# A change to a kernel

A Trainium2 kernel in Tile. Each change is traced through the code before it is run; then its result is given, and at the end why.

## The inputs

From the reference program:

~~~python
D_MODEL = 1024
BATCH = 1
SEQ = 1024
DEPTH = 1
DEC_BATCH = 1
DEC_SEQ = 1024
PAST_LEN = 128
HEAD_DIM = 64
A_HEADS = 8
A_KV = 2
B_HEADS = 8
B_KV = 2
A_WIDTH = A_HEADS * HEAD_DIM
B_WIDTH = B_HEADS * HEAD_DIM
WINDOW = 128
BLOCK = 128
N_META = 16
GRID_W = 64
ROPE_THETA = 10000.0
LN_EPS = 1e-5
RMS_EPS = 1e-6
NEG_INF = -1e30
ALPHA = (2.0 * DEPTH) ** 0.25
BETA = (8.0 * DEPTH) ** -0.25
IN_SPLITS = (A_HEADS * HEAD_DIM, A_KV * HEAD_DIM, A_KV * HEAD_DIM, A_WIDTH,
             B_HEADS * HEAD_DIM, B_KV * HEAD_DIM, B_KV * HEAD_DIM, B_WIDTH,
             D_MODEL, D_MODEL)
D_IN = sum(IN_SPLITS)
kernel_name = "hybrid_window_axial_gqa_encoder"
_drawn_inputs = setup_inputs
def setup_inputs(seed: int = 0) -> dict:
    key = jax.random.key(seed)
    ks = jax.random.split(key, 13)
    f32 = jnp.float32
    return {
        "x_prompt": jax.random.normal(ks[0], (BATCH, SEQ, D_MODEL), f32),
        "x_sample": jax.random.normal(ks[1], (DEC_BATCH, DEC_SEQ, D_MODEL), f32),
        "meta_tokens": jax.random.normal(ks[2], (N_META, D_MODEL), f32),
        "w_in": jax.random.normal(ks[3], (DEPTH, D_MODEL, D_IN), f32) * D_MODEL ** -0.5,
        "attn_a_sink": jax.random.normal(ks[4], (DEPTH, A_HEADS), f32) * 0.5,
        "q_norm_b": 1.0 + 0.02 * jax.random.normal(ks[5], (DEPTH, HEAD_DIM), f32),
        "k_norm_b": 1.0 + 0.02 * jax.random.normal(ks[6], (DEPTH, HEAD_DIM), f32),
        "w_branch_a": jax.random.normal(ks[7], (DEPTH, A_WIDTH, D_MODEL), f32) * (A_WIDTH ** -0.5 * BETA),
        "w_branch_b": jax.random.normal(ks[8], (DEPTH, B_WIDTH, D_MODEL), f32) * (B_WIDTH ** -0.5 * BETA),
        "w_out": jax.random.normal(ks[9], (DEPTH, D_MODEL, D_MODEL), f32) * (D_MODEL ** -0.5 * BETA),
        "ln_gain": 1.0 + 0.02 * jax.random.normal(ks[10], (DEPTH, D_MODEL), f32),
        "ln_bias": 0.02 * jax.random.normal(ks[11], (DEPTH, D_MODEL), f32),
    }
def setup_inputs(seed=0):
    import zlib
    import numpy as np
    out = dict(_drawn_inputs(seed))
    spreads = {}
    factors = {'meta_tokens': 8.0,
     'w_in': 4.794,
     'attn_a_sink': 8.0,
     'q_norm_b': 8.0,
     'k_norm_b': 8.0,
     'w_branch_a': 5.43,
     'w_branch_b': 8.0,
     'w_out': 4.8,
     'ln_gain': 2.919,
     'ln_bias': 2.83}
    for name, (base, spread) in spreads.items():
        noise = np.random.default_rng([zlib.crc32(name.encode()), seed]).standard_normal(out[name].shape)
        drawn = base * np.exp(spread * noise) if base else spread * noise
        out[name] = __import__('jax').numpy.asarray(drawn.astype(out[name].dtype))
    for name, factor in factors.items():
        out[name] = (out[name] * factor).astype(out[name].dtype)
    return out
~~~

## The kernel

This version passes the check below. Parts that the changes do not touch are left out, as marked.

~~~python
from contextlib import ExitStack
import heapq
import math
import re
from types import SimpleNamespace
import numpy as np
import concourse.bass as bass
from concourse import mybir
from concourse._compat import with_exitstack
F32 = mybir.dt.float32
F32R = mybir.dt.float32r
BF16 = mybir.dt.bfloat16
# ... lines 13 to 15 left out
AX = mybir.AxisListType
PSUM = bass.MemoryType.PSUM
DRAM = bass.MemoryType.DRAM
P = 128
D = 1024
S = 1024
NT = S // P
KT = D // P
HD = 64
NH = 8
# ... lines 26 to 36 stand in the diff
    "act": {"pe": 0.28, "act": 0.13, "dve": 0.15, "pool": 0.18, "dma": 0.18},
    "dve": {"pe": 0.26, "act": 0.13, "dve": 0.13, "pool": 0.16, "dma": 0.15},
    "pool": {"pe": 0.15, "act": 0.08, "dve": 0.09, "pool": 0.1, "dma": 0.15},
}
# ... lines 41 to 55 stand in the diff
COL = {"qa": 0, "ka": 512, "za": 768, "qb": 1280, "kb": 1792, "zb": 2048, "ga": 2560, "gb": 3584}
def constants():
    def table(pos, dim):
        inv = (np.float32(10000.0) ** (-np.arange(0, dim, 2, dtype=np.float32) / np.float32(dim))).astype(np.float32)
        ang = pos.astype(np.float32)[:, None] * inv[None]
        return np.cos(ang), np.sin(ang)
    def ta(pos):
        c, s = table(pos, 64)
        return np.stack([np.concatenate([c, c], 1), np.concatenate([-s, s], 1)], 1)
    def tb(row, col):
        cr, sr = table(row, 32)
        cc, sc = table(col, 32)
        return np.stack([np.concatenate([cr, cr, cc, cc], 1), np.concatenate([-sr, sr, -sc, sc], 1)], 1)
    tok = np.arange(S)
    meta = np.arange(NM)
    tiles = lambda t: np.ascontiguousarray(t.reshape(NT, P, 2, HD).transpose(1, 0, 2, 3)).astype(np.float32)
    c = {}
    c["rope_a"] = tiles(ta(tok + NM))
    c["rope_b"] = tiles(tb(tok // 64, tok % 64))
    c["rope_ma"] = ta(meta).astype(np.float32)
    c["rope_mb"] = tb(meta - NM, meta - NM).astype(np.float32)
# ... lines 77 to 89 stand in the diff
    def __init__(self, buf, shape, dims, box, steps=()):
        self.buf, self.shape, self.dims, self.box, self.steps = buf, tuple(shape), dims, box, steps
    def _with(self, shape, dims, box, *step):
        return View(self.buf, shape, dims, box, self.steps + (step,))
    def __getitem__(self, idx):
        full = idx if isinstance(idx, tuple) else (idx,)
        full += (slice(None),) * (len(self.shape) - len(full))
        shape, dims, box = [], [], list(self.box)
        for i, n, r in zip(full, self.shape, self.dims):
            one = not isinstance(i, slice)
            l, h, _ = (i, i + 1, 1) if one else i.indices(n)
            if r is not None:
                box[r] = (box[r][0] + l, box[r][0] + h)
            if not one:
                shape.append(h - l)
                dims.append(r)
        return self._with(shape, dims, box, "__getitem__", (idx,), {})
    def rearrange(self, pattern, **sizes):
        left, right = (re.findall(r"\([^)]*\)|\S+", side) for side in pattern.split("->"))
        size, dim = dict(sizes), {}
        for group, n, r in zip(left, self.shape, self.dims):
            names = group.strip("()").split()
            known = [size[k] for k in names if k in size]
            for k in names:
                size.setdefault(k, n // math.prod(known))
                dim[k] = r if len(names) == 1 else None
        groups = [g.strip("()").split() for g in right]
        return self._with([math.prod(size[k] for k in g) for g in groups],
                          [dim[g[0]] if len(g) == 1 else None for g in groups], self.box, "rearrange", (pattern,), sizes)
    def bitcast(self, dtype):
        return self._with(self.shape, self.dims, self.box, "bitcast", (dtype,), {})
    def unsqueeze(self, i):
        put = lambda t, v: (*t[:i], v, *t[i:])
        return self._with(put(self.shape, 1), put(self.dims, None), self.box, "unsqueeze", (i,), {})
    def to_broadcast(self, shape):
        return self._with(shape, [None] * len(shape), self.box, "to_broadcast", (shape,), {})
# ... lines 126 to 132 left out
        self.make, self.space, self.real, self.uses, self.before, self.ring = make, space, None, [], (), None
# ... lines 134 to 140 left out
        self.plan, self.real, self.id = plan, real, name
    def __getattr__(self, name):
        return lambda *a, **k: self.plan.record(self, name, a, k)
class Plan:
    def __init__(self, nc):
        self.ops, self.rings, self.key = [], {}, 0.0
        self.engines = [Engine(self, e, n) for e, n in
                        ((nc.tensor, "pe"), (nc.scalar, "act"), (nc.vector, "dve"), (nc.gpsimd, "pool"), (nc.sync, "dma"))]
        self.free = {e.id: 0.0 for e in self.engines}
        self.bus, self.tables = 0.0, None
    def tile(self, pool, shape, dtype, tag=None, name=None, bufs=1, space="sbuf"):
        name = name or tag
        buf = Buf(lambda: pool.tile(shape, dtype, name=name, **({"tag": tag, "bufs": bufs} if tag else {})), space)
        if tag is None:
            buf.real = buf.make()
        else:
            ring = buf.ring = self.rings.setdefault((id(pool), tag), [])
            buf.tag = tag
            ring.append(buf)
            for o in ring[-1 - bufs:-bufs]:
                o.over = True
            buf.before = [u[0] for o in ring[-1 - bufs:-bufs] + ring[-2 - bufs:-1 - bufs] for u in o.uses]
        return View(buf, shape, range(len(shape)), [(0, n) for n in shape])
    def record(self, eng, name, a, k):
# ... lines 165 to 170 left out
        for v in views:
            assert not v.buf.over, "the slot of a tile is given away before its last use"
            w = any(v is o for o in outs)
            bank = v.buf.space == "psum"
# ... lines 175 to 203 left out
    def issue(self):
# ... lines 205 to 217 left out
        for _ in self.ops:
            t, e = min((self.free[e] if ready[e] else max(self.free[e], wait[e][0][0]), e)
                       for e in self.free if ready[e] or wait[e])
            while wait[e] and wait[e][0][0] <= t:
# ... lines 222 to 247 left out
def encoder(ctx, tc, d, out):
# ... lines 249 to 251 left out
    dma = nc.sync.dma_start
    act = nc.scalar.activation
    tt = nc.vector.tensor_tensor
    ptt = nc.gpsimd.tensor_tensor
    mm = nc.tensor.matmul
    def pool(name, bufs, stack=ctx, space="sbuf", **k):
# ... lines 258 to 263 left out
    dram = pool("scratch", 1, space="dram")
    wp = pool("w", 1)
    xp = pool("x", 2)
# ... lines 267 to 271 left out
    ysc = [[dram.tile([P, 4, P], F32, name=f"ysc{b}_{i}") for i in range(2 * NT)] for b in range(2)]
# ... lines 273 to 276 left out
    def bank(tag, bufs, n=512):
        return ps_b.tile([P, n], F32, tag=tag, bufs=bufs)
    def rsqrt_steps(pool, x, n, rows, tag):
        y = pool.tile([P, n], F32, tag=tag + "y", name=tag + "y")[:rows]
        a = pool.tile([P, n], F32, tag=tag + "a", name=tag + "a")[:rows]
        ts, stt = nc.vector.tensor_scalar, nc.vector.scalar_tensor_tensor
# ... lines 283 to 303 left out
    def weight(pool, src, kt, tag, sub=None):
        cols = src.shape[1]
        hi = pool.tile([P, kt, cols], F32R, tag=tag + "h")
        lo = pool.tile([P, kt, cols], F32R, tag=tag + "l")
# ... lines 308 to 313 left out
        return (hi, lo), [lambda k=k, o=o: piece(k, o) for o in range(0, cols, n) for k in range(kt)]
# ... lines 315 to 319 left out
    def x_tile():
        return [xp.tile([P, KT, P], F32R, tag="x" + e) for e in "hl"]
    def load_x(src, x=None, k0=0, sub=None):
        hi, lo = x = x or x_tile()
        for k in range(0, src.shape[1], 4):
            f = xp.tile([P, 4, P], F32, tag="xf", bufs=XF)
# ... lines 326 to 345 left out
    def rope(pool, b, src, tab, nh, rows, tags):
        t1, t2, o = (pool.tile([P, nh, HD], F32, tag=tag, name="rope_" + tag, bufs=n)[:rows] for tag, n in tags)
        C, Sn = tab
        tt(out=t1, in0=src, in1=C.unsqueeze(1).to_broadcast([rows, nh, HD]), op=ALU.mult)
        nb, w = (1, 32) if b == 0 else (2, 16)
        s4 = src.rearrange("p h (b s w) -> p h b s w", b=nb, s=2)
        o4 = t2.rearrange("p h (b s w) -> p h b s w", b=nb, s=2)
# ... lines 353 to 358 left out
        def finish(rstd=None):
            if rstd is None:
                ptt(out=o, in0=t1, in1=t2, op=ALU.add)
            else:
                tt(out=o, in0=t1, in1=rstd.unsqueeze(2).to_broadcast([rows, nh, HD]), op=ALU.mult)
            return o
        return finish
    def rms_steps(pool, src, nh, rows, tag):
        sq = pool.tile([P, nh, HD], F32, tag=tag + "s", name=tag + "sq", bufs=1)[:rows]
        act(sq, src, AF.Square)
        ms = pool.tile([P, nh], F32, tag=tag + "ms", name=tag + "ms")[:rows]
        rstd, steps = rsqrt_steps(pool, ms, nh, rows, tag)
        steps = [lambda: nc.vector.reduce_sum(out=ms, in_=sq, axis=AX.X),
                 lambda: nc.vector.tensor_scalar(out=ms, in0=ms, scalar1=1.0 / HD, scalar2=1e-6, op0=ALU.mult, op1=ALU.add)] + steps
# ... lines 373 to 375 left out
    def gates(x, i, c, w, bank_, pool_, tag=("sg", 2), later=None):
        pg = bank(*bank_)
        project(pg, x, w, KT, 0, 512)
        sg = pool_.tile([P, 512], F32, tag=tag[0], name="sg", bufs=tag[1])
        def store(src=sg):
            act(sg, src, AF.Sigmoid)
            dma(gsc[i][c], sg)
        if later is None:
            store(pg)
        else:
            act(sg, pg, AF.Copy)
            later.append(store)
    GATE = [COL[n] + h for h in (0, 512) for n in ("ga", "gb")]
    ac_ctx, first = ExitStack(), ExitStack()
    ac = pool("ac", 1, ac_ctx)
    ws = pool("ws", 1, first)
    wk = pool("wk1", 2, first)
    stage = lambda: wk.tile([P, 512], F32, tag="wf", bufs=WF1)
# ... lines 394 to 400 left out
    ident = load(const, "ident", [P, P], d["ident"])
    def rope_tile(b):
        return ac.tile([P, NT, 2, HD], F32, tag=f"rope{b}", bufs=1)
    def fold(o, src, g):
        rows, nt = src.shape[0], src.shape[1]
        ptt(out=o[:, :, 0], in0=src[:, :, 0], in1=g[:rows].unsqueeze(1).to_broadcast([rows, nt, HD]), op=ALU.mult)
        g4 = g[:rows].rearrange("p (b s w) -> p b s w", b=2, s=2)
        for t in range(nt):
            s4 = src[:, t, 1].rearrange("p (b s w) -> p b s w", b=2, s=2)
            o4 = o[:, t, 1].rearrange("p (b s w) -> p b s w", b=2, s=2)
            for s in range(2):
                ptt(out=o4[:, :, s], in0=s4[:, :, s], in1=g4[:, :, 1 - s], op=ALU.mult)
        return o
    gains = ac.tile([P, 2, HD], F32, name="gains")
    for i, n in enumerate(("qg", "kg")):
        dma(gains[:, i], d[n].to_broadcast([P, HD]))
    rope_a = rope_tile(0)
    dma(rope_a, d["rope_a"])
# ... lines 419 to 429 stand in the diff
        rstd, steps = rms_steps(wk, kps[1], NKV, rows, "rq")
        rotated = [rope(wk, b, kps[b], tabs[b], NKV, rows, (ROPE_TAGS, (("ra1", 1), ("ra2", 1), ("rao", 2)))[b]) for b in range(2)]
        act(vs[:, :, :, 0:64], vps, AF.Copy)
        tt(out=vs[:, :, :, 64:128], in0=vps, in1=vs[:, :, :, 0:64].bitcast(F32), op=ALU.subtract)
# ... lines 434 to 440 stand in the diff
        act(s1[up, :, 0], tr[up], AF.Copy)
        act(s1[up, :, 1], tr[dn], AF.Copy)
        act(s1[dn, :, 1], tr[dn], AF.Copy)
        tt(out=s1[dn, :, 0], in0=tr[up], in1=s1[up, :, 0].bitcast(F32), op=ALU.subtract)
        tt(out=s1[dn, :, 1], in0=tr[dn], in1=s1[dn, :, 1].bitcast(F32), op=ALU.subtract)
    def meta():
        xm = xp.tile([P, KT, NM], F32, tag="xf", name="xm", bufs=XF)
        dma(xm, d["metat"])
        rope_m = [load(ac, "rope_ma", [NM, 1, 2, HD], d["rope_ma"].unsqueeze(1)),
                  load(ac, "rope_mb", [NM, 1, 2, HD], d["rope_mb"].unsqueeze(1))]
        fold(rope_m[1], rope_m[1], gains[:, 1])
        xm_ = [wk.tile([P, KT, NM], F32R, tag="xm" + e, bufs=1) for e in "hl"]
        nc.vector.tensor_copy(xm_[0], xm)
        tt(out=xm_[1], in0=xm, in1=xm_[0].bitcast(F32), op=ALU.subtract)
        psm = misc()[:NM]
        project(psm, xm_, wkv, KT, 0, 512)
# ... lines 457 to 497 stand in the diff
    for i in range(2 * NT):
        g, t = i // NT, i % NT
        nx = x
        ps = misc()
        keep_x(x, i)
        project(ps, x, wkv, KT, 0, 512)
        if i + 1 < 2 * NT:
            nx = load_x(d["xt"][i + 1]) if i else x1
# ... lines 506 to 517 stand in the diff
        if i >= 2 * NT - 2:
            late.append(x)
        else:
            gates(x, i, 0, wg[0], ("pj", 1), wk)
        if i == 2:
            meta()
            attention_constants()
        if i == 4:
            w[0, 0] = load_weight(wp, w_in(COL["qa"]), KT, "w0")
        x = nx
    gates(late[0], 2 * NT - 2, 0, wg[0], ("pj", 1), wk)
    early = kept_x(0)
    gates(late[1], 2 * NT - 1, 0, wg[0], ("o", 1), wk)
    plan.issue()
    first.close()
# ... lines 533 to 562 stand in the diff
        ps = []
        def fetch():
            blk["x"] = early if (b, g, t) == (0, 0, 0) else kept_x(g * NT + t)
        def fill(which, i):
            if i == 0:
                ps.append(bank("o" if which and (b, g, t) == (0, 0, 0) else "pj", 1))
            xh, xl = blk["x"]
            wh, wl = w[b, which]
            mm(ps[-1], lhsT=xh[:, i], rhs=wh[:, i], start=i == 0, stop=False)
            mm(ps[-1], lhsT=xh[:, i], rhs=wl[:, i], start=False, stop=False)
            mm(ps[-1], lhsT=xl[:, i], rhs=wh[:, i], start=False, stop=i == KT - 1)
        def rotate():
            q3 = ps[0].rearrange("p (h e) -> p h e", h=NH)
            if b:
                blk["rstd"], blk["steps"] = rms_steps(wk, q3, NH, P, "rq")
            blk["rot"] = rope(wk, b, q3, (rqs[b][:, t, 0], rqs[b][:, t, 1]), NH, P, ROPE_TAGS)
        def rotated():
            blk["q"] = blk["rot"](blk.get("rstd")).rearrange("p h e -> p (h e)")
        def silu():
            z = blk["z"] = wk.tile([P, 512], F32, tag="z", name="z")
            act(z, ps[1], AF.Tanh, scale=0.5)
            nc.vector.scalar_tensor_tensor(out=z, in0=z, scalar=1.0, in1=ps[1], op0=ALU.add, op1=ALU.mult)
        at(t0 - 0.7 * ln, fetch, ("fetch", b))
        for k in range(KT):
            at(t0 + 0.5 + k * (ln * 0.7 - 0.5) / KT, lambda k=k: fill(0, k), ("fillq", b))
            at(t0 + ln + 0.2 + k * ln * 0.8 / KT, lambda k=k: fill(1, k), ("fillz", b))
        at(t0 + ln * 0.7 + 0.1, rotate, "rotate")
        if b:
            for i in range(13):
                at(t0 + ln * 0.7 + 1.0 + 0.35 * i, lambda i=i: blk["steps"][i](), ("rotated", b))
            at(t0 + ln * 0.7 + 6.0, rotated, ("rotated", b))
# ... lines 594 to 770 stand in the diff
    rqs = [rope_a, rope_bq]
    def weight_b(i, t0):
        c = COL[("qb", "zb")[i]]
        pieces = []
        def piece(k):
            if k == 0:
                w[1, i], pieces[:] = weight(wp, w_in(c), KT, f"w{i}", (None, ptt)[WSUB[i]])
# ... lines 778 to 789 stand in the diff
                if (b, g) == (0, 1) and t == NT - 2:
# ... lines 791 to 801 stand in the diff
        fn()
    plan.key = 1e6
    raw = []
    wg = [load_weight(wp, w_in(GATE[2 + i]), KT, f"w{i}", (None, ptt)[WSUB[2 + i]]) for i in range(2)]
    x = kept_x(0)
    for i in range(2 * NT):
        nx = kept_x(i + 1) if i + 1 < 2 * NT else None
        for c in range(2):
            if i <= GSPLIT:
                gates(x, i, 2 + c, wg[c], ("pj", 1), wk, (ROPE_TAGS + (("rqs", 1),))[2 * i + c], raw)
            else:
                gates(x, i, 2 + c, wg[c], ("st", 2), wk)
        x = nx
        if i == GSPLIT:
            plan.key = 2e6
            for store in raw:
                store()
            plan.issue()
            att.close()
# ... lines 821 to 826 stand in the diff
            wb = [u for u, _ in wb]
        if i > GSPLIT:
            for p in pieces[:2]:
                p()
            pieces = pieces[2:]
    for p in pieces:
        p()
    wo = [load_weight(wp, d["w_out"][:, c * 512:(c + 1) * 512], KT, f"w{c}") for c in range(2)]
    for t, n in zip(lnp, ("ln_gain", "ln_bias")):
        dma(t, d[n].to_broadcast([P, D]))
    def load_y(i):
        y = x_tile()
        for b in range(2):
            load_x(ysc[b][i], y, 4 * b)
        sg = wk.tile([P, 4, 512], F32, tag="sg")
        for c in range(4):
            dma(sg[:, c], gsc[i][c])
        return y, sg
    nxt = load_y(0)
    for i in range(2 * NT):
# ... lines 847 to 854 stand in the diff
        for c in range(4):
            tt(out=sg[:, c], in0=us[c], in1=sg[:, c], op=ALU.mult)
        if i + 1 < 2 * NT:
            nxt = load_y(i + 1)
        dma(xr, d["xtok"][i * P:(i + 1) * P])
# ... lines 860 to 866 stand in the diff
            tr = tr.rearrange("p (c q) -> p c q", c=4)
            act(mh[:, r], tr, AF.Copy)
            tt(out=ml[:, r], in0=tr, in1=mh[:, r].bitcast(F32), op=ALU.subtract)
        stats = wk.tile([P, 2, 6], F32, tag="stats")
        for c in range(2):
            pw = misc()
            project(pw, (mh, ml), wo[c], KT, 0, 512)
            xc = xr[:, c * 512:(c + 1) * 512]
            nc.vector.scalar_tensor_tensor(out=xc, in0=xc, scalar=ALPHA, in1=pw, op0=ALU.mult, op1=ALU.add)
# ... lines 876 to 878 left out
        nc.vector.tensor_scalar(out=mv[:, 1:2], in0=mv[:, 1:2], scalar1=1e-5, scalar2=None, op0=ALU.add)
        stt = nc.vector.scalar_tensor_tensor
        stt(out=xr, in0=xr, scalar=mv[:, 0:1], in1=lnp[0], op0=ALU.subtract, op1=ALU.mult)
        rstd = rsqrt(wk, mv[:, 1:2], 1, P, "ln")
        for c in range(2):
            cs = slice(c * 512, (c + 1) * 512)
            stt(out=xr[:, cs], in0=xr[:, cs], scalar=rstd, in1=lnp[1][:, cs], op0=ALU.mult, op1=ALU.add)
            dma(out[i // NT][0, (i % NT) * P:(i % NT + 1) * P, cs], xr[:, cs])
    plan.issue()
_OUTS = [((1, 1024, 1024), "float32"), ((1, 1024, 1024), "float32")]
def kernel(**inputs):
# ... lines 890 to 893 left out
    a = {n: np.asarray(v) for n, v in inputs.items()}
    xs = np.concatenate([a["x_prompt"][0], a["x_sample"][0]], 0)
    arrs = {
        "xt": xs.reshape(2 * NT, P, KT, P).transpose(0, 3, 2, 1),
        "xtok": xs,
        "metat": a["meta_tokens"].reshape(NM, KT, P).transpose(2, 1, 0),
        "w_in": a["w_in"][0],
        "wkv": np.concatenate([a["w_in"][0][:, c:c + 256] for c in (COL["ka"], COL["kb"])], 1),
        "sink": a["attn_a_sink"],
# ... lines 903 to 913 left out
    for name, v in arrs.items():
        v = np.ascontiguousarray(v)
        arrays[f"in_{name}_dram"] = v
        args[name] = nc.dram_tensor(f"in_{name}_dram", v.shape, _mybir.dt.from_np(v.dtype), kind="ExternalInput").ap()
    outs = []
    for i, (shape, dtype) in enumerate(_OUTS):
        dt = _mybir.dt.from_np(np.dtype(dtype))
        outs.append(nc.dram_tensor(f"out_{i}_dram", shape, dt, kind="ExternalOutput").ap())
# ... lines 922 to 925 left out
~~~

## The check

Each version is built for the chip and then run in the instruction-level simulator with its race detector on. The run must end, and the outputs must be finite and agree with the reference within bounds. A version can fail by a data race, a semaphore race, a deadlock, NaN or inf, wrong values, a read of memory that it has not written, or a refusal by the build. The simulator fills memory that was never written with NaN and refuses most reads of bytes that still belong to an earlier tile. Tile gives a tile its slot at its first write; tiles of one tag take their slots in the order in which the code first writes them, while other ready work may be reordered; a deadlock over slots is found when the kernel is built.

## Change 1, to the kernel above

~~~diff
--- before.py
+++ after.py
@@ -26,11 +26,8 @@
 NKV = 2
 G = 4
 NM = 16
-CK = 512
-NC = S // CK
-CT = CK // P
 XF = 3
-WF, WF1 = 3, 8
+WF1 = 8
 GSPLIT = 1
 DELAY = {
     "pe": {"pe": 0.0, "act": 0.2, "dve": 0.2, "pool": 0.22, "dma": 0.2},
@@ -41,15 +38,17 @@
 TABLES = {AF.Exp: "exp", AF.Tanh: "exp", AF.Sigmoid: "sigmoid"}
 TABLE_LOAD = 1.28
 DMA_ISSUE, DMA_START, DMA_DONE = 0.475, 1.1, 0.9
-PB = (4, 3, 3)
+PB = (7, 3, 3)
+KB = 5
+BC, BR = 348, 116
+NB = 3
 OFF = (3, 3)
 ROPE_TAGS = (("rq1", 1), ("rq2", 1), ("rqo", 2))
-EARLY = (3.7, 10.0)
-LEAD = 4.55
 WSUB = (0, 1, 1, 1)
-BOOST = {"rotate": 12, "silu": 12, ("fillq", 0): 2.3, ("fillz", 0): 0.4, ("max", 0): 1.8, ("maxima", 0): 1.8, ("shift", 1): -1.2,
-         ("scores", 0): 1.3, ("split_p", 1): -0.6, ("values", 0): -4.9, ("scale_z", 0): 4.1}
-POOL_SPLITS = ()
+BOOST = {"rotate": 12, "silu": 12}
+LN = (11.2, 18.0)
+AT = ({"queries": 15.0, "scores": 8.0, "head": 1.0, "exps": 2.0, "part": 2.5},
+      {"queries": 21.0, "scores": 6.0, "head": 4.0, "exps": 1.5, "part": 2.5})
 ALPHA = 2.0 ** 0.25
 SCALE = HD ** -0.5
 NEG = -1e30
@@ -77,13 +76,9 @@
     m = np.zeros((P, 400), np.float32)
     q = np.arange(P)[:, None]
     k = np.arange(P)[None, :]
-    m[:, 0:128] = np.where(k >= q, 0.0, NEG)
-    m[:, 256:384] = np.where(k <= q, 0.0, NEG)
+    m[:, 0:128] = np.where(k >= q, 0.0, -NEG)
+    m[:, 272:400] = np.where(k <= q, 0.0, -NEG)
     c["mask"] = m
-    c["delta"] = -np.eye(NH, dtype=np.float32)
-    o = np.zeros((10, NKV, CK), np.float32)
-    o[:8] = 1.0
-    c["ones"] = o
     c["ident"] = np.eye(P, dtype=np.float32)
     return c
 class View:
@@ -419,11 +414,10 @@
     rope_bk = rope_tile(1)
     dma(rope_bk, d["rope_b"])
     fold(rope_bk, rope_bk, gains[:, 1])
-    scratch = lambda name, shape: [[[dram.tile(shape, F32, name=f"{name}{b}{g}{c}") for c in range(NC)] for g in range(2)]
-                                   for b in range(2)]
-    kd1 = [[[dram.tile([P, NKV, S], F32, name=f"kd1a{g}")] for g in range(2)], scratch("kd1", [P, NKV, CK])[1]]
-    kd2 = scratch("kd2", [74, NKV, CK])
-    vd = scratch("vd", [P, CT, NKV, P])
+    scratch = lambda name, shape: [[dram.tile(shape, F32, name=f"{name}{b}{g}") for g in range(2)] for b in range(2)]
+    kd = scratch("kd", [P, NKV, S])
+    vd = scratch("vd", [S, NKV, P])
+    vmd = dram.tile([NM, 2, NKV, P], F32, name="vmd")
     def keys_values(ps, rows, tabs, s1, vs):
         kps = [ps[:, b * 256:b * 256 + 128].rearrange("p (v e) -> p v e", v=NKV) for b in range(2)]
         vps = ps.rearrange("p (b c) -> p b c", b=2)[:, :, 128:256].rearrange("p b (v e) -> p b v e", v=NKV)
@@ -434,7 +428,7 @@
         for step in steps:
             step()
         kd = [rotated[0](), rotated[1](rstd)]
-        tr = bank("tr", 2)[:, 0:2 * P].rearrange("p (b t) -> p b t", b=2)[:, :, :rows]
+        tr = bank("sx", 3)[:, 0:2 * P].rearrange("p (b t) -> p b t", b=2)[:, :, :rows]
         for b in range(2):
             nc.tensor.transpose(tr[:, b], kd[b].rearrange("p v e -> p (v e)"), ident[:rows, :rows])
         up, dn = slice(0, 64), slice(64, 128)
@@ -457,41 +451,17 @@
         s1 = wk.tile([P, 2, NKV, P], F32R, tag="s1")[:, :, :, :NM]
         sv = wk.tile([P, 2, NKV, P], F32R, tag="sv")[:NM]
         keys_values(psm, NM, [(r[:, 0, 0], r[:, 0, 1]) for r in rope_m], s1, sv)
-        for b in range(2):
-            (k1, k2), v = mk[b], vm[b]
-            for t in (k1, k2, v):
-                nc.vector.memset(t.bitcast(F32), 0.0)
-            nc.vector.memset(k2[64:72, :, 0:NM + 1].bitcast(F32), 1.0)
-            nc.vector.memset(k2[64:74, :, NM:NM + 1].bitcast(F32), 1.0)
-            nc.vector.tensor_copy(k1[:, :, 0:NM], s1[:, b].bitcast(F32))
-            nc.vector.tensor_copy(k2[0:64, :, 0:NM], s1[0:64, b].bitcast(F32))
-            for r in (0, 32):
-                nc.vector.tensor_copy(v[r:r + NM], sv[:, b].bitcast(F32))
-            for g in range(2):
-                for c in range(NC):
-                    dma(kd2[b][g][c][64:74], d["ones"])
-    mk = [(ac.tile([P, NKV, 32], F32R, name=f"mk1{b}"), ac.tile([74, NKV, 32], F32R, name=f"mk2{b}")) for b in range(2)]
-    vm = [ac.tile([64, NKV, P], F32R, name=f"vm{b}") for b in range(2)]
+        nc.vector.tensor_copy(mk, s1[:, :, :, 0:NM].bitcast(F32))
+        dma(vmd, sv.bitcast(F32))
+    mk = ac.tile([P, 2, NKV, NM], F32R, name="mk")
     mask = ac.tile([P, 400], BF16, name="mask")
-    xrow = ac.tile([P, NH], F32, name="xrow")
-    sink8 = ac.tile([P, NH], F32, name="sink8")
-    skh = ac.tile([1, NH], F32R, name="skh")
-    skl = ac.tile([1, NH], F32, name="skl")
-    mbuf = [ac.tile([P, 74], F32, name=f"mbuf{i}") for i in range(3)]
+    nsink = ac.tile([P, NH], F32, name="nsink")
     def attention_constants():
         m = wk.tile([P, 512], F32, tag="sg", name="maskf")[:, 0:400]
         dma(m, d["mask"])
         nc.vector.tensor_copy(mask, m)
-        dma(xrow[64:72], d["delta"])
-        dma(sink8, d["sink"].to_broadcast([P, NH]))
-        nc.vector.tensor_scalar_mul(sink8, sink8, 1.0 / SCALE)
-        nc.vector.tensor_copy(skh, sink8[0:1])
-        tt(out=skl, in0=sink8[0:1], in1=skh.bitcast(F32), op=ALU.subtract)
-        dma(xrow[72:73], skh.bitcast(F32))
-        dma(xrow[73:74], skl)
-        for t in mbuf:
-            nc.vector.memset(t, 0.0)
-            nc.vector.memset(t[:, 72:74], 1.0)
+        dma(nsink, d["sink"].to_broadcast([P, NH]))
+        nc.vector.tensor_scalar_mul(nsink, nsink, -1.0)
     wg = []
     w, late = {}, []
     wg[:] = [load_weight(p_, w_in(c), KT, tag) for p_, tag, c in ((ws, "w3", GATE[0]), (wp, "w1", GATE[1]))]
@@ -506,12 +476,10 @@
         s1 = wk.tile([P, 2, NKV, P], F32R, tag="s1")
         sv = wk.tile([P, 2, NKV, P], F32R, tag="sv")
         keys_values(ps, P, [(r[:, t, 0], r[:, t, 1]) for r in (rope_a, rope_bk)], s1, sv)
-        ch, j = t // CT, t % CT
-        cs = slice(j * P, (j + 1) * P)
+        ts = slice(t * P, (t + 1) * P)
         for b in range(2):
-            dma(kd1[b][g][ch if b else 0][:, :, cs if b else slice(t * P, (t + 1) * P)], s1[:, b].bitcast(F32))
-            dma(kd2[b][g][ch][0:64, :, cs], s1[0:64, b].bitcast(F32))
-            dma(vd[b][g][ch][:, j], sv[:, b].bitcast(F32))
+            dma(kd[b][g][:, :, ts], s1[:, b].bitcast(F32))
+            dma(vd[b][g][ts], sv[:, b].bitcast(F32))
         gates(x, i, 1, wg[1], ("o", 1), wk)
         if i == 2 * NT - 1:
             w[0, 1] = load_weight(wp, w_in(COL["za"]), KT, "w1")
@@ -533,30 +501,44 @@
     att = ExitStack()
     kvp = pool("kv", 3, att, reuse_waits="tile")
     wk = pool("wk", 2, att, reuse_waits="tile")
-    stage = lambda: xp.tile([P, 512], F32, tag="wf", bufs=WF)
+    stage = lambda: xp.tile([P, 4, P], F32, tag="xf", name="wf", bufs=XF).rearrange("p a b -> p (a b)")
     line = []
     def at(time, fn, boost=None):
         line.append((time, len(line), fn, BOOST.get(boost, 0.0)))
     chunks = {}
     def window(t):
         return max(t - 1, 0), min(t + 2, NT)
+    def keys(b, c):
+        if b:
+            n = min(S - c * BC, BC)
+            return [(False, c * BC, n)] + [(True, 0, NM)] * (c == NB - 1)
+        lo, hi = window(c)
+        return [(False, lo * P, (c + 1 - lo) * P), (True, 0, NM)] + [(False, (c + 1) * P, P)] * (hi > c + 1)
+    def rows(b, c):
+        return sum(n for *_, n in keys(b, c)) // (4 if b == 0 else 3) if b == 0 or c < NB - 1 else BR
     def chunk(b, g, e, c):
         if (b, g, e, c) not in chunks:
-            if e == 2:
-                t = kvp.tile([P, CT, NKV, P], F32R, tag="v", name="v")
-                dma(t.bitcast(F32), vd[b][g][c])
-            elif e == 1:
-                t = kvp.tile([P, NKV, CK], F32R, tag="k2", name="k2")
-                dma(t[0:74].bitcast(F32), kd2[b][g][c])
+            at_ = 0
+            if e:
+                t = kvp.tile([P, 4, NKV, P], F32R, tag="v", name="v", bufs=4)
+                r = rows(b, c)
+                for meta_, i, m in keys(b, c):
+                    while m:
+                        j, o = divmod(at_, r)
+                        k, w = (m // r * r, m // r) if o == 0 and m >= r else (min(m, r - o), 1)
+                        src = vmd[0:NM, b] if meta_ else vd[b][g]
+                        dst = t[o:o + k // w, j:j + w].bitcast(F32)
+                        dma(dst, src[i:i + k].rearrange("(w p) v e -> p w v e", w=w))
+                        at_, i, m = at_ + k, i + k, m - k
             else:
-                t = kvp.tile([P, NKV, CK], F32R, tag="k1", name="k1", bufs=4)
-                if b:
-                    dma(t.bitcast(F32), kd1[1][g][c])
-                else:
-                    lo, hi = window(c)
-                    n = (hi - lo) * P
-                    dma(t[:, :, 0:n].bitcast(F32), kd1[0][g][0][:, :, lo * P:hi * P])
-                    nc.gpsimd.tensor_copy(t[:, :, n:n + NM], mk[0][0][:, :, 0:NM].bitcast(F32))
+                t = kvp.tile([P, NKV, 400], F32R, tag="k", name="k", bufs=KB)
+                for meta_, i, m in keys(b, c):
+                    o = t[:, :, at_:at_ + m]
+                    if meta_:
+                        nc.gpsimd.tensor_copy(o, mk[:, b].bitcast(F32))
+                    else:
+                        dma(o.bitcast(F32), kd[b][g][:, :, i:i + m])
+                    at_ += m
             chunks[b, g, e, c] = t
         return chunks[b, g, e, c]
     def block_proj(b, g, t, blk, t0, ln):
@@ -594,177 +576,130 @@
         else:
             at(t0 + ln * 0.7 + 0.5, rotated, ("rotated", b))
         at(t0 + ln + ln * 0.8 + 0.2, silu, "silu")
+    up, dn = slice(0, 64), slice(64, 128)
+    def queries(kvh, blk, s):
+        tr = bank("tr", 1).rearrange("p (c q) -> p c q", c=4)[:, 0:2]
+        for c in range(2):
+            nc.tensor.transpose(tr[:, c], blk["q"][:, (2 * kvh + c) * P:(2 * kvh + c + 1) * P], ident)
+        q1 = s["q1"] = wk.tile([P, 512], F32R, tag="q1", name="q1", bufs=3)
+        q2 = s["q2"] = wk.tile([P, 512], F32R, tag="q2", name="q2", bufs=3)
+        nc.gpsimd.memset(q2[dn].bitcast(F32), 0.0)
+        q1p = q1.rearrange("p (c s q) -> p c s q", c=2, s=2)
+        q2p = q2.rearrange("p (c s q) -> p c s q", c=2, s=2)
+        act(q1p[up, :, 0], tr[up], AF.Copy, scale=-SCALE)
+        act(q1p[dn, :, 1], tr[dn], AF.Copy, scale=-SCALE)
+        act(q1p[dn, :, 0], tr[up], AF.Copy, scale=-SCALE)
+        act(q1p[up, :, 1], tr[dn], AF.Copy, scale=-SCALE)
+        for i, r in enumerate((up, dn)):
+            nc.vector.scalar_tensor_tensor(out=q2p[up, :, i], in0=tr[r], scalar=-SCALE, in1=q1p[r, :, i].bitcast(F32),
+                                           op0=ALU.mult, op1=ALU.subtract)
+    def gather(s):
+        o4 = s["o"].rearrange("p (a s q) -> p a s q", a=2, s=2)
+        oc = wk.tile([P, 2, P], F32, tag="oc", name="oc", bufs=1)
+        yu = s["yu"] = wk.tile([P, 2, P], F32, tag="yu", name="yu", bufs=1)
+        act(oc[up], o4[dn, :, 0], AF.Copy)
+        act(oc[dn], o4[up, :, 1], AF.Copy)
+        tt(out=yu[up], in0=o4[up, :, 0], in1=oc[up], op=ALU.add)
+        tt(out=yu[dn], in0=o4[dn, :, 1], in1=oc[dn], op=ALU.add)
+    def scale_z(kvh, blk, s):
+        rs = s["rs"][:, :, 0]
+        nc.vector.reciprocal(rs, rs)
+        zr = s["zr"] = wk.tile([P, G, HD], F32, tag="zr", name="zr", bufs=1)
+        ptt(out=zr, in0=blk["z"].rearrange("p (h e) -> p h e", h=NH)[:, kvh * G:(kvh + 1) * G],
+            in1=rs.unsqueeze(2).to_broadcast([P, G, HD]), op=ALU.mult)
+    def gate(b, g, t, kvh, s):
+        tr = bank("tr", 1)
+        for c in range(2):
+            nc.tensor.transpose(tr[:, c * P:(c + 1) * P], s["zr"][:, 2 * c:2 * c + 2].rearrange("p h e -> p (h e)"), ident)
+        y = wk.tile([P, 2, P], F32, tag="y", name="y")
+        nc.vector.scalar_tensor_tensor(out=y, in0=tr[:, 0:256].rearrange("p (c q) -> p c q", c=2), scalar=0.5,
+                                       in1=s["yu"], op0=ALU.mult, op1=ALU.mult)
+        dma(ysc[b][g * NT + t][:, 2 * kvh:2 * kvh + 2], y)
     def unit(b, g, t, kvh, blk, t0, ln):
-        key_chunk = lambda e, c: chunk(b, g, e, c)
-        nr = 74 if b == 0 else 72
-        nm = NM + 1 if b == 0 else NM
-        tiles = list(range(NT)) if b else [j for j in (t - 1, t, t + 1) if 0 <= j < NT]
-        ns = len(tiles) + 1
-        par = (2 * (NT * (2 * b + g) + t) + kvh) % 3
-        s = {}
-        up, dn = slice(0, 64), slice(64, 128)
-        def queries():
-            s["mx"] = wk.tile([P, 2, G], F32, tag="mx", name="mx")
-            tr = bank("tr", 2).rearrange("p (c q) -> p c q", c=4)[:, 0:2]
-            for c in range(2):
-                nc.tensor.transpose(tr[:, c], blk["q"][:, (2 * kvh + c) * P:(2 * kvh + c + 1) * P], ident)
-            q1 = s["q1"] = wk.tile([P, 512], F32R, tag="q1", name="q1", bufs=3)
-            q2 = s["q2"] = wk.tile([P, 512], F32R, tag="q2", name="q2", bufs=3)
-            q1p = q1.rearrange("p (c s q) -> p c s q", c=2, s=2)
-            q2p = q2.rearrange("p (c s q) -> p c s q", c=2, s=2)
-            act(q1p[up, :, 0], tr[up], AF.Copy)
-            act(q1p[dn, :, 1], tr[dn], AF.Copy)
-            act(q1p[dn, :, 0], tr[up], AF.Copy)
-            act(q1p[up, :, 1], tr[dn], AF.Copy)
-            tt(out=q2p[up, :, 0], in0=tr[up], in1=q1p[up, :, 0].bitcast(F32), op=ALU.subtract)
-            tt(out=q2p[up, :, 1], in0=tr[dn], in1=q1p[dn, :, 1].bitcast(F32), op=ALU.subtract)
-        def maxima_a(h2):
-            mx = s["mx"]
-            lo, hi = window(t)
-            n = (hi - lo) * P
-            ww = n + NM
-            m0 = 0 if t > 0 else P
-            sx = bank("sx", 1, 1024).rearrange("p (h k) -> p h k", h=2)
-            for h in range(2):
-                mm(sx[:, h, 0:ww], lhsT=s["q1"][:, (h2 + h) * P:(h2 + h + 1) * P], rhs=key_chunk(0, t)[:, kvh, 0:ww],
-                   start=True, stop=True)
-            for h in range(2):
-                junk = wk.tile([P, 400], BF16, tag="junk", name="junk", bufs=1)
-                wm = n if t == NT - 1 else ww
-                nc.vector.tensor_tensor_reduce(
-                    out=junk[:, 0:wm], in0=sx[:, h, 0:wm], in1=mask[:, m0:m0 + wm], op0=ALU.add, op1=ALU.max,
-                    scale=1.0, scalar=-3e38, accum_out=mx[:, 0, h2 + h:h2 + h + 1])
-            if t == NT - 1:
-                nc.vector.reduce_max(out=mx[:, 1, h2:h2 + 2], in_=sx[:, :, n:ww], axis=AX.X)
-                if h2:
-                    tt(out=mx[:, 0], in0=mx[:, 0], in1=mx[:, 1], op=ALU.max)
-        def maxima_b(h):
-            mx, q_h = s["mx"], s["q1"][:, h * P:(h + 1) * P]
-            sx = bank("sx", 1, 1024)
-            for c in range(NC):
-                mm(sx[:, c * 512:(c + 1) * 512], lhsT=q_h, rhs=key_chunk(0, c)[:, kvh], start=True, stop=True)
-            nc.vector.reduce_max(out=mx[:, 0, h:h + 1], in_=sx, axis=AX.X)
-        def maxima_meta():
-            mx = s["mx"]
-            trm = bank("tr", 2)[:, 0:G * NM].rearrange("p (h m) -> p h m", h=G)
-            for i in range(G):
-                mm(trm[:, i], lhsT=s["q1"][:, i * P:(i + 1) * P], rhs=mk[b][0][:, kvh, 0:NM], start=True, stop=True)
-            nc.vector.reduce_max(out=mx[:, 1], in_=trm, axis=AX.X)
-        def maxima():
-            mx = s["mx"]
-            tt(out=mbuf[par][:, 64 + kvh * G:64 + (kvh + 1) * G], in0=mx[:, 0],
-               in1=mx[:, 1] if b else sink8[:, kvh * G:(kvh + 1) * G], op=ALU.max)
-        def shift():
-            q2 = s["q2"]
-            tr = bank("tr", 2)[0:74, 0:P]
-            nc.tensor.transpose(tr, mbuf[par], ident)
+        cs = list(range(NB)) if b else [t]
+        n = [sum(m for *_, m in keys(b, c)) for c in cs]
+        r = rows(b, t if b == 0 else 0)
+        np_ = [-(-m // r) for m in n]
+        parts = [(i, j) for i, m in enumerate(np_) for j in range(m)]
+        m0 = 0 if t > 0 else P
+        heads = slice(kvh * G, (kvh + 1) * G)
+        s = {"p": {}, "part": {}}
+        def scores(h):
+            if h == 0:
+                s["mn"] = wk.tile([P, G, NB], F32, tag="mn", name="mn", bufs=4)
+                s["nb"] = wk.tile([P, G], F32, tag="nb", name="nb", bufs=4)
+                s["rs"] = wk.tile([P, G, NB], F32, tag="rs", name="rs", bufs=4)
+            s["sx", h] = []
+            for i, c in enumerate(cs):
+                sx = bank("sx", 3)[:, 0:n[i]]
+                s["sx", h].append(sx)
+                k = chunk(b, g, 0, c)[:, kvh, 0:n[i]]
+                for q in "q1", "q2":
+                    mm(sx, lhsT=s[q][:, h * P:(h + 1) * P], rhs=k, start=q == "q1", stop=q == "q2")
+            for i, sx in enumerate(s["sx", h]):
+                mn = s["mn"][:, h, i:i + 1]
+                if b:
+                    nc.vector.tensor_reduce(out=mn, in_=sx, op=ALU.min, axis=AX.X)
+                else:
+                    p = s["p"][h, 0] = wk.tile([P, 400], F32, tag=f"p{h if h < 3 else kvh}", name="p", bufs=PB[0])
+                    nc.vector.tensor_tensor_reduce(
+                        out=p[:, 0:n[i]], in0=sx, in1=mask[:, m0:m0 + n[i]], op0=ALU.add, op1=ALU.min,
+                        scale=1.0, scalar=3e38, accum_out=mn)
+        def shift(h):
+            mn, nb, stt = s["mn"], s["nb"], nc.vector.scalar_tensor_tensor
+            if b:
+                stt(out=nb[:, h:h + 1], in0=mn[:, h, 0:1], scalar=mn[:, h, 1:2], in1=mn[:, h, 2:3], op0=ALU.min, op1=ALU.min)
+            elif h == 1 or h == 3:
+                hs = slice(h - 1, h + 1)
+                tt(out=nb[:, hs], in0=mn[:, hs, 0], in1=nsink[:, kvh * G + h - 1:kvh * G + h + 1], op=ALU.min)
+        def exps(h):
+            for i, sx in enumerate(s["sx", h]):
+                if b:
+                    s["p"][h, i] = wk.tile([P, 400], F32, tag=f"p{i}", name="p", bufs=PB[0])
+                p = s["p"][h, i][:, 0:n[i]]
+                act(p, sx if b else p, AF.Exp, scale=-1.0, bias=s["nb"][:, h:h + 1], accum_out=s["rs"][:, h, i:i + 1])
+        def sinks():
+            se = wk.tile([P, G], F32, tag="se", name="se")
+            ptt(out=se, in0=s["nb"], in1=nsink[:, heads], op=ALU.subtract)
+            act(se, se, AF.Exp)
+            ptt(out=s["rs"][:, :, 0], in0=s["rs"][:, :, 0], in1=se, op=ALU.add)
+        def sums():
+            for i in (1, 2):
+                ptt(out=s["rs"][:, :, 0], in0=s["rs"][:, :, 0], in1=s["rs"][:, :, i], op=ALU.add)
+        def part(k):
+            i, j = parts[k]
+            m = min(r, n[i] - j * r)
+            st = bank("st", 2)[0:m]
             for h in range(G):
-                act(q2[64:nr, h * P:(h + 1) * P], tr[64:nr], AF.Copy, scale=xrow[64:nr, kvh * G + h:kvh * G + h + 1])
-        def scores(i):
-            j = NT if i == 0 else tiles[i - 1]
-            m = 32 if i == 0 else P
-            if i == 0:
-                k1, k2 = (k[0:r, kvh] for k, r in zip(mk[b], (P, nr)))
-            else:
-                part = lambda c, o: c[:, kvh, o * P:(o + 1) * P]
-                k1 = part(key_chunk(0, j // CT), j % CT) if b else part(key_chunk(0, t), j - window(t)[0])
-                k2 = part(key_chunk(1, j // CT), j % CT)[0:nr]
-            pst = bank("st", 2)[0:m]
-            mm(pst, lhsT=k1, rhs=s["q1"], start=True, stop=False)
-            mm(pst, lhsT=k2, rhs=s["q2"][0:nr], start=False, stop=True)
-            p = wk.tile([P, 512], F32, tag="p", name="p", bufs=PB[0])[0:m]
-            ph = wk.tile([P, 512], F32R, tag="ph", name="ph", bufs=PB[1])
-            s[i] = [p, ph]
-            act(p, pst, AF.Exp, scale=SCALE)
-            if b == 0 and i and j != t:
-                sg = 1 if j < t else -1
-                p3 = p.rearrange("p (h q) -> p h q", h=G)
-                nc.gpsimd.affine_select(out=p3, in_=p3, pattern=[[0, G], [-sg, P]], base=0,
-                                        channel_multiplier=sg, compare_op=ALU.is_ge, fill=0.0)
-            else:
-                act(ph[0:m], pst, AF.Exp, scale=SCALE)
-        def split_p(i):
-            p, ph = s[i]
-            j = NT if i == 0 else tiles[i - 1]
-            if i == 0:
-                tt(out=ph[32:64], in0=p, in1=ph[0:32].bitcast(F32), op=ALU.subtract)
-                return
-            if b == 0 and j != t:
-                nc.vector.tensor_copy(ph, p)
-            pl = wk.tile([P, 512], F32R, tag="pl", name="pl", bufs=PB[2])
-            (ptt if b and i in POOL_SPLITS else tt)(out=pl, in0=p, in1=ph.bitcast(F32), op=ALU.subtract)
-            s[i].append(pl)
-        def sums(i):
-            p = s[i][0]
-            if i == 0:
-                return
-            if i == 2:
-                s["acc"] = wk.tile([P, 512], F32, tag="acc", name="acc")
-                ptt(out=s["acc"], in0=s[1][0], in1=p, op=ALU.add)
-                ptt(out=s["acc"][0:nm], in0=s["acc"][0:nm], in1=s[0][0][0:nm], op=ALU.add)
-            elif i > 2:
-                ptt(out=s["acc"], in0=s["acc"], in1=p, op=ALU.add)
-        def values(i):
-            if i == 0:
+                nc.tensor.transpose(st[:, h * P:(h + 1) * P], s["p"][h, i][:, j * r:j * r + m], ident)
+            ph = wk.tile([P, 512], F32R, tag="ph", name="ph", bufs=PB[1])[0:m]
+            pl = wk.tile([P, 512], F32R, tag="pl", name="pl", bufs=PB[2])[0:m]
+            s["part"][k] = ph, pl
+            act(ph, st, AF.Copy)
+            tt(out=pl, in0=st, in1=ph.bitcast(F32), op=ALU.subtract)
+        def values(k):
+            if k == 0:
                 s["o"] = bank("o", 1)
-                mm(s["o"], lhsT=vm[b][:, kvh], rhs=s[0][1][0:64], start=True, stop=False)
-                return
-            _, ph, pl = s[i]
-            vt = key_chunk(2, tiles[i - 1] // CT)[:, tiles[i - 1] % CT, kvh]
-            mm(s["o"], lhsT=vt, rhs=ph, start=False, stop=False)
-            mm(s["o"], lhsT=vt, rhs=pl, start=False, stop=i == ns - 1)
-        def gather():
-            o4 = s["o"].rearrange("p (a s q) -> p a s q", a=2, s=2)
-            oc = wk.tile([P, 2, P], F32, tag="oc", name="oc", bufs=1)
-            yu = s["yu"] = wk.tile([P, 2, P], F32, tag="yu", name="yu", bufs=1)
-            act(oc[up], o4[dn, :, 0], AF.Copy)
-            act(oc[dn], o4[up, :, 1], AF.Copy)
-            tt(out=yu[up], in0=o4[up, :, 0], in1=oc[up], op=ALU.add)
-            tt(out=yu[dn], in0=o4[dn, :, 1], in1=oc[dn], op=ALU.add)
-        def row_sums():
-            rs = s["rs"] = wk.tile([P, G], F32, tag="rs", name="rs")
-            tr = bank("tr", 2)
-            for h in range(G):
-                nc.tensor.transpose(tr[:, h * P:(h + 1) * P], s["acc"][:, h * P:(h + 1) * P], ident)
-            nc.vector.reduce_sum(out=rs, in_=tr.rearrange("p (h q) -> p h q", h=G), axis=AX.X)
-        def scale_z():
-            rs = s["rs"]
-            nc.vector.reciprocal(rs, rs)
-            zr = s["zr"] = wk.tile([P, G, HD], F32, tag="zr", name="zr", bufs=1)
-            ptt(out=zr, in0=blk["z"].rearrange("p (h e) -> p h e", h=NH)[:, kvh * G:(kvh + 1) * G],
-                in1=rs.unsqueeze(2).to_broadcast([P, G, HD]), op=ALU.mult)
-        def gate():
-            tr = bank("tr", 2)
-            for c in range(2):
-                nc.tensor.transpose(tr[:, c * P:(c + 1) * P], s["zr"][:, 2 * c:2 * c + 2].rearrange("p h e -> p (h e)"), ident)
-            y = wk.tile([P, 2, P], F32, tag="y", name="y")
-            nc.vector.scalar_tensor_tensor(out=y, in0=tr[:, 0:256].rearrange("p (c q) -> p c q", c=2), scalar=0.5,
-                                           in1=s["yu"], op0=ALU.mult, op1=ALU.mult)
-            dma(ysc[b][g * NT + t][:, 2 * kvh:2 * kvh + 2], y)
-        slot = ln / ns
-        lead = LEAD
-        e = t0 - EARLY[b]
-        if b:
-            at(e - 13.4, queries, ("queries", b))
-            for h in range(G):
-                at(e - 11.2 + 1.4 * h, lambda h=h: maxima_b(h), ("max", b))
-            at(e - 9, maxima_meta, ("maxima_meta", b))
-        else:
-            at(e - 12.5, queries, ("queries", b))
-            at(e - 10.3, lambda: maxima_a(0), ("max", b))
-            at(e - 8.3, lambda: maxima_a(2), ("max", b))
-        at(e - 6.3, maxima, ("maxima", b))
-        at(e - 5.5, shift, ("shift", b))
-        for i in range(ns):
-            ti = t0 + i * slot
-            at(ti - lead, lambda i=i: scores(i), ("scores", b))
-            at(ti - lead + 1.0, lambda i=i: split_p(i), ("split_p", b))
-            at(ti - lead + 1.05, lambda i=i: sums(i), ("sums", b))
-            at(ti, lambda i=i: values(i), ("values", b))
-        at(t0 + ln - slot + 0.45, gather, ("gather", b))
-        at(t0 + ln + 1.4, row_sums, ("row_sums", b))
-        at(t0 + ln + 2.4, scale_z, ("scale_z", b))
-        at(t0 + ln + 5.0, gate, ("gate", b))
+            i, j = parts[k]
+            m = min(r, n[i] - j * r)
+            v = chunk(b, g, 1, cs[i])[0:m, j, kvh]
+            for e, p in enumerate(s["part"][k]):
+                mm(s["o"], lhsT=v, rhs=p, start=k + e == 0, stop=k + e == len(parts))
+        T = AT[b]
+        at(t0 - T["queries"], lambda: queries(kvh, blk, s), ("queries", b))
+        for h in range(G):
+            th = t0 - T["scores"] - T["head"] * (G - 1 - h)
+            at(th, lambda h=h: scores(h), ("scores", b))
+            at(th + 1.0, lambda h=h: shift(h), ("shift", b))
+            at(th + T["exps"] + (0 if b or h % 2 else T["head"]), lambda h=h: exps(h), ("exps", b))
+        at(t0 - T["scores"] + 4.0, sums if b else sinks, ("sums", b))
+        slot = ln / len(parts)
+        for k in range(len(parts)):
+            at(t0 + k * slot - T["part"], lambda k=k: part(k), ("part", b))
+            at(t0 + k * slot, lambda k=k: values(k), ("values", b))
+        at(t0 + ln - slot + 0.45, lambda: gather(s), ("gather", b))
+        at(t0 + ln + 2.4, lambda: scale_z(kvh, blk, s), ("scale_z", b))
+        at(t0 + ln + 5.0, lambda: gate(b, g, t, kvh, s), ("gate", b))
     rope_bq = rope_tile(1)
     dma(rope_bq, d["rope_b"])
     fold(rope_bq, rope_bq, gains[:, 0])
@@ -778,12 +713,12 @@
             pieces[k]()
         for k in range(KT):
             at(t0 + 0.9 * k, lambda k=k: piece(k))
-    clock, last = 0.0, 10.3
+    clock, last = 0.0, LN[0]
     for b in range(2):
         for g in range(2):
             for t in range(NT):
                 blk = {}
-                ln = 16.0 if b or (g == 1 and t == NT - 1) else 10.3
+                ln = LN[b or g == 1 and t == NT - 1]
                 block_proj(b, g, t, blk, clock - min(3, 2.6 + 0.2 * t if b > g else 3) * last, last)
                 for kvh in range(NKV):
                     unit(b, g, t, kvh, blk, clock + kvh * ln, ln)
@@ -791,11 +726,10 @@
                     weight_b(0, clock - 3.0)
                     weight_b(1, clock + 2 * ln - 11)
                 nb, ng = (b, g + 1) if g == 0 else (b + 1, 0)
-                if nb < 2:
-                    for e in range(3):
-                        for c in range(NC):
-                            if t == NT - 1 and (c == 0 or e == 0 and nb):
-                                at(clock + 0.1 * e + 0.2 * c, lambda e=e, c=c, nb=nb, ng=ng: chunk(nb, ng, e, c))
+                if nb < 2 and t == NT - 1:
+                    for e in range(2):
+                        for c in range(NB if nb else 2):
+                            at(clock + ln * ((0, 0.1, 1), (0, 1.4, 1.75))[e][c], lambda e=e, c=c, nb=nb, ng=ng: chunk(nb, ng, e, c))
                 clock, last = clock + 2 * ln, ln
     for time, _, fn, boost in sorted(line, key=lambda e: e[:2]):
         plan.key = time - boost
@@ -821,6 +755,7 @@
             ac_ctx.close()
             wd = pool("wd", 1, reuse_waits="tile")
             wk = pool("wk3", 2, reuse_waits="tile")
+            stage = lambda: wk.tile([P, 512], F32, tag="wf", bufs=4)
             wb = [weight(wd, d[n], 4, n) for n in ("wba", "wbb")]
             lnp = [wk.tile([P, D], F32, name=n, bufs=1) for n in ("ln_gain", "ln_bias")]
             pieces = [p for _, ps in wb for p in ps]
@@ -847,8 +782,7 @@
         y, sg = nxt
         mh, ml = (wk.tile([P, KT, P], F32R, tag="m" + e, bufs=1) for e in "hl")
         xr = wk.tile([P, D], F32, tag="xr")
-        sx = bank("sx", 1, 1024)
-        us = [bank("pj", 1), bank("o", 1), sx[:, 0:512], sx[:, 512:1024]]
+        us = [bank("pj", 1), bank("o", 1), bank("sx", 3), bank("sx", 3)]
         for c in range(4):
             half, b = c // 2, c % 2
             project(us[c], [t[:, 4 * b:4 * b + 4] for t in y], wb[b], 4, half * 512, 512)
@@ -860,7 +794,7 @@
         for half in range(2):
             m = sg[:, 2 * half]
             ptt(out=m, in0=m, in1=sg[:, 2 * half + 1], op=ALU.add)
-            tr = bank("tr", 2)
+            tr = bank("tr", 1) if half else bank("sx", 3)
             for c in range(4):
                 nc.tensor.transpose(tr[:, c * P:(c + 1) * P], m[:, c * P:(c + 1) * P], ident)
             r = slice(4 * half, 4 * half + 4)
~~~

### Trace

1. Hunks in order.
- Constants: `CK`, `NC`, `CT`, `WF`, `EARLY`, `LEAD` go; `PB[0]` is 7; `KB`, `BC`, `BR`, `NB`, `LN`, `AT` come.
- `constants`: mask sign flips, third block moves to 272:400; `delta` and `ones` go.
- Scratch: `kd`, `vd`, `vmd` replace `kd1`, `kd2`, `vd`.
- `keys_values`: `tr` comes from tag "sx".
- `meta`, `attention_constants`: one `mk`, one `nsink`.
- Key loop: two stores per branch.
- `chunk`: tags "k" and "v"; `stage` shares "xf".
- `unit`: scores now have queries on partitions; P is transposed by TensorE.
- Schedule, prefetch, final-phase `stage`, and the tail's banks.

2. PSUM. Are there more than eight banks? "sx" 3, "tr" 1, "st" 2, "o" 1, "pj" 1 is eight, each `[P, 512]` F32. Before, "sx" was one tile of 1024 and "tr" was two: also eight. `misc()` is in left-out lines and cannot be judged. The tail takes two "sx" for `us`, reads both in the multiply by `sg`, then takes a third for `tr`, so no live tile loses its slot.

3. Names and first writers. `mk` is written by `nc.vector.tensor_copy(mk, s1[:, :, :, 0:NM]...)`, shape `[P,2,NKV,16]` on both sides. `vmd` is stored from `sv`, `[16,2,NKV,P]`. Both happen at i = 2, before the attention section. `vd[b][g][ts]` over t = 0..7 fills all 1024 rows, as does `kd`.

4. Are the key and mask columns aligned? Local t = 3: `keys` gives 256 + 16 + 128 = 400, and the mask has previous, own (zero), meta (zero), next. t = 0: 128 + 16 + 128 = 272 with `m0 = 128`, reading 128:400. t = 7: 256 + 16 = 272 from 0. All three agree.

5. Signs. Queries carry `-SCALE`, so sx is the negative score. Masked entries gain +1e30 and the reduction is a min. `nb = min(mn, nsink)` is minus the maximum. `act(..., scale=-1.0, bias=nb)` gives exp(score − max), zero for masked keys. `sinks` forms exp(nb − nsink) = exp(sink − max). The axial branch takes the min of three columns and has no sink, as before.

6. Split precision. Keys are stacked [hi; lo]; q1 is [qhi; qhi]; q2 is [qlo; 0], with `memset(q2[dn])` clearing the lower half. Both matmuls together give hi·qhi + lo·qhi + hi·qlo. P is split into ph and pl after its transpose. Of the split products only lo·qlo is left out, as before.

7. Value loads, by hand. Local middle, r = 100: 256 rows become k = 200, w = 2 into columns 0–1; 56 into column 2; meta at partitions 56:72; 28 at 72:100; 100 in column 3. Edge t = 0, r = 68: 68; 60; meta 8 at 60:68 and 8 at 0:8 of column 2; 60 at 8:68; 68. Edge t = 7: 204 with w = 3, then 52, then meta at 52:68. Axial: 348 = 3·116; the last chunk has 232, 96, and meta at 96:112. `part` uses m = 112 there, since 344 − 232 = 112. Thus `v[0:m, j, kvh]` is fully written and the order equals the key order.

8. Accumulation flags. `start=k + e == 0` holds once; `stop=k + e == len(parts)` holds only at the last k with e = 1. P transposes have input `[128, m]` and output `st[0:m]`, all four heads in one bank; nothing accumulates between them.

9. Does any ring trip `assert not v.buf.over`? Axial unit: scores at t0−18, −14, −10, −6, exps 1.5 later, so three "sx" are released before the next head. The next unit starts at t0.

10. Ring "p2" is the tight one. A unit writes it at t0−16.5, −12.5, −8.5, −4.5; the next at t0+1.5, 5.5, 9.5, 13.5. The eighth tile takes head 0's slot at t0+13.5, and `part(8)` reads head 0 at t0 + 16 − 2.5 = t0+13.5. This is a tie; the sort falls back to the list index, where the earlier unit comes first. Could rounding of 22.4 break it? Summing fifteen times in doubles gives 336 − 2⁻⁴⁴. Offsets are multiples of a half, so only the crossing of 512 can round. There, t0 = 498 − 2⁻⁴⁴: t0 + 16 rounds to 514, minus 2.5 is 511.5; the next clock rounds to 516, minus 6 plus 1.5 is 511.5. The tie holds, and the slot is free.

11. Local p tags: about 17 units of lifetime at a spacing of 11.2, at most two tiles per unit; seven suffice. At the branch change the last local part is at 354 + 11 = 365, after three axial writes.

12. Chunk rings. Axial g change, clock 624: "k" takes c0', c1' (five live), and c2' at 642 displaces c0, last read at 636. "v": c1' at 649.2 displaces c0, last read at 646; c2' at 655.5 displaces c1, last read at 652. Local to axial: t = 7, c0, c1, c2 are four in four slots, though c2's load ties with the last read at 367.5.

13. Other rings. "pj": the second axial block fills at 358.1, after the previous silu at 357.8. "rqo": at the same place queries at 369 precede the displacing rotate at 370.3. "yu": gate at t0+ln+5 precedes the next gather at t0+ln+8.85. `w0` is reloaded from 310.6, last read near 309.3; `w1` from 325, last read near 321.6.

14. Space in attention, bytes, taking 2 as the default bufs: weights 65536; x and xf 22528; ac 10816; ident 512; kv 16000 + 16384; wk about 78600, of which p 33600. The sum is near 210400, against about 212992 for the 208 KiB that the Trainium skill gives for SBUF. It is near but inside; small left-out tiles leave some doubt. The final phase comes to about 211800 with the new "wf".

15. Engines. GpSimd touches only SBUF here (`memset`, `mk` copies, `sinks`, `sums`). ScalarE and VectorE both read `st`, but pl needs ph, so they are ordered. The Trainium skill's PSUM page limits VectorE to one PSUM tensor input; `tensor_tensor_reduce` has sx and an SBUF mask. The `rs` columns read in `sums` are all written by exps through `accum_out`.

16. No fault was followed to a failure. The riskiest new access is head 0's p2 read in `part(8)`, closed by `sorted(line, key=lambda e: e[:2])`. Residual risks are the space margin and unseen lines. The forecast is a pass.

Verdict before the run: it passes the check (chance of passing: 84 in 100).

### Result

The version passed the check. It also gave the right result on a Trainium2 chip.

## Why change 1 passed

A near version read memory that it had not written, or went out of bounds:

~~~text
RuntimeError: Attempt to read data for sbuf tensor nb_2967 (id: 396) accessed memory that's potentially conflicting with
  - wf_678 (line 148, id: 98)
~~~

From that version to this one:

~~~diff
--- before.py
+++ after.py
@@ -692,5 +692,5 @@
             at(th, lambda h=h: scores(h), ("scores", b))
             at(th + 1.0, lambda h=h: shift(h), ("shift", b))
-            at(th + T["exps"], lambda h=h: exps(h), ("exps", b))
+            at(th + T["exps"] + (0 if b or h % 2 else T["head"]), lambda h=h: exps(h), ("exps", b))
         at(t0 - T["scores"] + 4.0, sums if b else sinks, ("sums", b))
         slot = ln / len(parts)
~~~

In the local branch one `shift` serves two heads. `elif h == 1 or h == 3:` writes `nb[:, hs]` for h−1 and h, so heads 0 and 2 must not run `exps`, which reads `bias=s["nb"][:, h:h + 1]`, before the next head's `shift`.

With `"scores": 8.0, "head": 1.0, "exps": 2.0`, the heads start at t0−11, −10, −9 and −8. `shift(1)` falls at t0−9 and `shift(3)` at t0−7. In the near version `exps(0)` also fell at t0−9 and `exps(2)` at t0−7. `sorted(line, key=lambda e: e[:2])` breaks ties by list index, and the lower head was appended first, so `exps` was recorded before its `nb` columns were written.

The message fits: a read of `nb_2967` meets bytes that still belong to `wf_678`. It does not name the reading instruction; `exps(0)` is likely.

Here `(0 if b or h % 2 else T["head"])` moves the even heads to t0−8 and t0−6, one unit after their `shift`. Odd heads read at t0−8 and t0−6 too. The axial branch writes `nb` per head at th+1.0 and reads at th+1.5. The rule is define before use in recorded order; it comes from the code and the checker's message.

The trace in hindsight. The forecast was right, but no step tested the deciding order. Step 5 checked the value of `nb = min(mn, nsink)` and step 9 timed only the axial heads; the local pairing of `shift` with `exps` was never timed. Step 16's "riskiest new access" was the p2 tie, which recounts as safe, while a near version without the one-unit `nb` margin failed.

Step 13 is false in "queries at 369 precede the displacing rotate at 370.3": `rqo` has two slots, so that rotate displaces the last local block's tile, last read by queries at 354 − 15 = 339.

Steps 2 and 14 leaned on left-out lines (`misc()`, small tiles); the pass settles that the build fits the space. Step 10's rounding of the clock was not run separately.

To carry over. When a schedule places functions by time and one call writes a value for a pair of heads, compute the write and read times for each head of the pair, and resolve ties by append order.
